# A change to a kernel

A Trainium2 kernel in raw Bass. Each change is traced through the code before it is run; then its result is given, and at the end why.

## The inputs

From the reference program:

~~~python
D_MODEL = 1024
BATCH = 1
SEQ = 256
DEPTH = 2
N_A_LAYERS = DEPTH // 2
N_B_LAYERS = DEPTH - N_A_LAYERS
A_HEADS = 8
A_DK = 128
A_DV = 128
A_KEY_W = A_HEADS * A_DK
A_VAL_W = A_HEADS * A_DV
A_CONV_CH = 2 * A_KEY_W + A_VAL_W
A_IN_W = A_CONV_CH + A_VAL_W + 2 * A_HEADS
CONV_W = 4
CHUNK = 64
B_HEADS = 8
B_DH = 128
B_W = B_HEADS * B_DH
MOBA_BLOCK = 256
MOBA_TOPK = 3
Q_SUB = 32
N_BUCKETS = 32
MAX_DIST = 2048
EPS = 1e-6
N_MIXERS = 2
RET_HEADS = 4
RET_QK_DIM = D_MODEL // RET_HEADS
RET_V_DIM = 2 * D_MODEL // RET_HEADS
RET_QK_WIDTH = RET_HEADS * RET_QK_DIM
RET_WIDTH = RET_HEADS * RET_V_DIM
ROPE_BASE = 10000.0
ATT_HEADS = 16
ATT_HEAD_DIM = 2 * D_MODEL // ATT_HEADS
ATT_WIDTH = ATT_HEADS * ATT_HEAD_DIM
LEFT_CHUNKS = 8
BAND = (LEFT_CHUNKS + 1) * CHUNK
MAX_REL = 2 * CHUNK
N_RET_LAYERS = (DEPTH + 1) // 2
N_ATT_LAYERS = DEPTH // 2
_drawn_inputs = setup_inputs
def setup_inputs(seed=0):
    out = dict(first_inputs(seed))
    for name, value in second_inputs(seed + 1).items():
        if name != "x":
            out[name + "_2"] = value
    return out
def setup_inputs(seed=0):
    import zlib
    import numpy as np
    out = dict(_drawn_inputs(seed))
    spreads = {}
    factors = {'a_norm_g': 4.999,
     'a_out_norm_g': 8.0,
     'kv_norm_g': 8.0,
     'b_norm_g': 8.0,
     'rel_bias': 2.736,
     'final_norm_g': 4.723,
     'att_q_g_2': 7.877,
     'att_k_g_2': 7.725}
    for name, (base, spread) in spreads.items():
        noise = np.random.default_rng([zlib.crc32(name.encode()), seed]).standard_normal(out[name].shape)
        drawn = base * np.exp(spread * noise) if base else spread * noise
        out[name] = jnp.asarray(drawn.astype(out[name].dtype))
    for name, factor in factors.items():
        out[name] = (out[name] * factor).astype(out[name].dtype)
    return out
~~~

## The kernel

This version passes the check below. Parts that the changes do not touch are left out, as marked.

~~~python
import numpy as np
import concourse.bass as bass
from concourse import mybir
from contextlib import ExitStack
P = 128
S = 256
D = 1024
KT = D // P
HEADS = 8
DH = 128
EPS = 1e-6
F32 = mybir.dt.float32
F32R = mybir.dt.float32r
I32 = mybir.dt.int32
U8 = mybir.dt.uint8
ALU = mybir.AluOpType
ACT = mybir.ActivationFunctionType
AX = mybir.AxisListType
NEG = -1e30
COLS = {}
_at = 0
for _name, _n in (("a_norm", 8), ("kv_norm", 8), ("b_norm", 8), ("final_norm", 8), ("norm2", 16), ("ret_gn", 16),
# ... lines 23 to 26 left out
N_COLS = _at
C_IDENT, C_CAUSAL, C_STRICT, C_ONEHOT, N_CONST = 0, 128, 256, 384, 640
LEVELS = 7
N_CHUNKS = 112
RAW = 3
UNITS = 4
ADA_UNITS = 48
JOB_OUT_A, JOB_B, JOB_OUT_B, JOB_C, JOB_OUT_C, JOB_D, JOB_OUT_D, N_JOBS = 16, 20, 36, 40, 64, 68, 100, 104
def chunks_of(job):
    if job < JOB_OUT_C:
        return [job]
    if job < JOB_D:
        return [JOB_OUT_C + 2 * (job - JOB_OUT_C) + h for h in range(2)]
    if job < JOB_OUT_D:
        return [job + 4]
    return [JOB_OUT_D + 4 + 2 * (job - JOB_OUT_D) + h for h in range(2)]
def laid_at(c):
    if c < 12:
        return 3 * (c // 2) + 1 - c % 2 if c < 8 else 3 * (c - 8) + 2
    if JOB_B <= c < JOB_OUT_B:
        return c + (0, 1, -1, 0)[(c - JOB_B) % 4]
    return c
def two_blocks(nc, x_in, wts, ada_w, cols_in, const_in, lmask_in, w_ab, rel_b, rel_d, dtab, pos, out,
               scr_b, scr_d):
    ctx = ExitStack()
    with ctx:
        def sb(name, shape, dt=F32):
            return ctx.enter_context(nc.sbuf_tensor(name, shape, dt))
        def sem(name):
            return ctx.enter_context(nc.semaphore(name))
# ... lines 57 to 62 left out
        early = early_ctx.enter_context(nc.sbuf_tensor("early", [P, 8192], F32))
        early_ctx.close()
        ohi = sb("ohi", [P, 16, S], F32R)
        olo = sb("olo", [P, 16, S], F32R)
        x = sb("x", [P, KT, S])
        ring = sb("ada_ring", [P, 2, KT, 128])
        cols = sb("columns", [P, N_COLS])
        cst = sb("cst", [P, N_CONST])
        ones = sb("ones", [P, P])
        epsc = sb("epsc", [P, 4])
        ident_r = sb("ident_r", [P, P], F32R)
# ... lines 74 to 82 left out
        def col(name, k=0):
            return cols[:, COLS[name] + k:COLS[name] + k + 1]
        def A(at, *shape, parts=P):
            n = int(np.prod(shape))
            v = ar[0:parts, at:at + n]
            if len(shape) == 2:
                v = v.rearrange("p (a b) -> p a b", a=shape[0])
            if len(shape) == 3:
                v = v.rearrange("p (a b c) -> p a b c", a=shape[0], b=shape[1])
            return v
        def E(at, *shape):
            v = early[:, at:at + int(np.prod(shape))]
            if len(shape) == 2:
                v = v.rearrange("p (a b) -> p a b", a=shape[0])
            return v
# ... lines 98 to 145 left out
        ps = [ctx.enter_context(nc.psum_tensor(f"ps{i}", [P, 512], F32)) for i in range(8)]
        pj = [ps[0], ps[1]]
        ssb = ps[2]
        def slot(k):
            return ps[6 + k % 2], turn_free[k % 2], k // 2
        def slot_of_level(lv, g):
            return 2 + 4 * (lv - 1) + g + (0, 0, 1, 1, 2, 3, 4)[lv]
        def slot_of_values(i):
            return slot_of_level((1, 3, 4, 5)[i], 3) + 1
        def left_of(lv):
            return lambda v: v.rearrange("p (a two b) -> p a two b", two=2, b=1 << lv)[:, :, 0, :]
        def v2(b, w=S):
            return b[:, :].rearrange("p (a b) -> p a b", b=w)
        def turned_bank(hh, soft0):
            return ps[(7 if soft0 else 2) if hh else 5][:, 0:3 * P]
        def group_banks(g):
            return (ps[0], ps[1], ps[7], ps[2]) if g % 2 else (ps[3], ps[4], ps[5], ps[6])
# ... lines 163 to 180 left out
        ss_ok_sem = sem("ss_ok")
        ss_read_sem = sem("ss_read")
# ... lines 183 to 265 left out
        def _(sp):
# ... lines 267 to 289 left out
            for n in range(4):
                J = JOB_OUT_D + n
# ... lines 292 to 295 left out
        def _(pool):
            pool.memset(ones[:, :], 1.0).then_inc(ones_ok_sem, 1)
            pool.memset(epsc[:, 0:1], EPS).then_inc(ones_ok_sem, 1)
            pool.memset(epsc[:, 1:2], 1.0).then_inc(ones_ok_sem, 1)
# ... lines 300 to 310 left out
            def ada_unit(u):
                b = ring[:, u % 2, :, :]
                pool.wait_ge(ada_in[u % 2], 16 * (u // 2 + 1))
                pool.tensor_tensor(b, b, sil[:, :].unsqueeze(2).to_broadcast([P, KT, P]), ALU.mult).then_inc(ada_step_sem, 1)
                pool.wait_ge(ada_step_sem, 3 * u + 1)
                pool.tensor_tensor(b[:, 0:4, :], b[:, 0:4, :], b[:, 4:8, :], ALU.add).then_inc(ada_step_sem, 1)
                pool.wait_ge(ada_step_sem, 3 * u + 2)
                pool.tensor_tensor(b[:, 0:2, :], b[:, 0:2, :], b[:, 2:4, :], ALU.add).then_inc(ada_step_sem, 1)
                pool.wait_ge(ada_step_sem, 3 * u + 3)
                if u >= 6:
                    pool.wait_ge(ada_used_sem, u - 5)
                pool.tensor_tensor(ada_sum[:, u % 6, :], b[:, 0, :], b[:, 1, :], ALU.add).then_inc(ada_mul_sem, 1)
# ... lines 323 to 369 left out
                pool.dma_start(bias_d[:, h0:h0 + 8, 0:256], bass.AP(scr_d.tensor, 127 + 512 * h0, [[16 * 512 - 1, P], [512, 8], [1, 256]])).then_inc(bias_ok_sem, 16)
                pool.dma_start(bias_d[:, h0:h0 + 8, 256:384], bass.AP(scr_d.tensor, 255 + 512 * h0, [[16 * 512 - 1, P], [512, 8], [1, 128]])).then_inc(bias_ok_sem, 16)
            pool.wait_ge(bias_ok_sem, 32 + 64)
            pool.memset(bias_d[0:64, :, 192:256], NEG).then_inc(boot_sem, 1)
            pool.memset(bias_d[0:64, :, 320:384], NEG).then_inc(boot_sem, 1)
            for u in range(42, ADA_UNITS):
                ada_unit(u)
        @block.tensor
        def _(pe):
            own_ss = [0]
            def mm(o, l, r, start, stop, skip=True):
                return pe.matmul(o, l, r, start=start, stop=stop, skip_group_check=skip)
            def bank_empty(J):
                if J < 14:
                    pe.wait_ge(conv_ok_sem, max(J - 1, 0))
                else:
                    pe.wait_ge(bank_free[J % 2], max(J // 2 - 6, 0))
            def job(J, form, hi, lo, ready=None, split=None, at={}, heads=2):
                bank = v2(pj[J % 2])
                bank_empty(J)
                cs = chunks_of(J)
                for n, c in enumerate(cs):
                    for half in range(2):
                        unit = 2 * c + half
                        pe.wait_ge(lo_ok_sem, unit + 1)
                        for kk in range(4):
                            k = 4 * half + kk
                            kx = 8 * n + k
                            if kx in at:
                                at[kx]()
                            if split is not None and kx % heads == 0:
                                pe.wait_ge(o_split_sem, split + kx // heads + 1)
                            if ready is not None and n == 0:
                                pe.wait_ge(h_ok_sem, ready + k + 1)
                            for t in range(2):
                                w = slice(t * P, t * P + P)
                                for a, (ws, hs) in enumerate(((whi, hi), (whi, lo), (wlo, hi))):
                                    first = n == 0 and k == 0 and t == 0 and a == 0
                                    last = n == len(cs) - 1 and k == KT - 1 and a == 2
                                    if form == "T":
                                        m = mm(bank[:, t, :], ws[:, unit % UNITS, kk, w], hs[:, kx, :], first, last)
                                    else:
                                        m = mm(bank[:, t, :], hs[:, kx, w], ws[:, unit % UNITS, kk, :], first, last)
                        m.then_inc(w_units_sem, 1)
            def sums(src, n, width, cnt_sem, cnt):
                pe.wait_ge(ss_read_sem, own_ss[0])
                for t in range(n):
                    if cnt_sem is not None:
                        pe.wait_ge(cnt_sem, cnt(t))
                    m = mm(ssb[:, 0:width], ones[:, :], src(t), t == 0, t == n - 1)
                m.then_inc(ss_ok_sem, 1)
                own_ss[0] += 1
            def ada(u):
                if u % 6 == 0:
                    pe.wait_ge(mod_ok_sem, u // 6)
                pe.wait_ge(ada_mul_sem, u + 1)
                mm(ps[7][:, u % 6:u % 6 + 1], ada_sum[:, u % 6, :], ones[:, 0:1], True, True).then_inc(ada_used_sem, 1)
            pe.wait_ge(ones_ok_sem, 6)
            sums(lambda t: xsq_a[:, 4 * (t // 2) + t % 2, :], 4, S, sq_ok_sem, lambda t: t // 2 + 1)
            pe.wait_ge(const_in_sem, 16)
            def key_sums(i):
                pe.wait_ge(ksq_ok_sem, i + 1)
                for hh in range(2):
                    for c in range(2):
                        n = 8 * c + 2 * i + hh
                        m = mm(ps[7][:, n:n + 1], ksq[i % 2][:, hh, c * P:c * P + P], ones[:, 0:1], True, True)
                m.then_inc(ss_col_sem, 1)
            for i in range(4):
                job(2 * i, "T", hhi, hlo, ready=0 if i == 0 else None)
                if i == 0:
                    pe.wait_ge(ab_in_sem, 16)
                    for k in range(KT):
                        m = mm(ps[3][0:16, 0:S], A(6144, 8, 16)[:, k, :], hf_a[:, k, :], k == 0, k == KT - 1)
                    m.then_inc(ab_ok_sem, 1)
                    pe.wait_ge(rel_in_sem, 16)
                    mm(ps[4][0:8, 0:S], A(8192, 8, parts=32), onehot, True, True).then_inc(bias_ps_sem, 1)
                if i == 2:
                    pe.wait_ge(rows_ok_sem, 2)
                    for c in range(2):
                        for r in range(2):
                            m = pe.transpose(ps[5][:, c * 32 + 16 * r:c * 32 + 16 * r + 16], r16[:, r, c * P:c * P + P], ident[0:16, 0:16])
                    m.then_inc(rowsT_ok_sem, 1)
                job(2 * i + 1, "T", hhi, hlo)
                key_sums(i)
            def parts(J, s0, s1):
                for s in range(s0, s1):
                    unit = 2 * J + s // 4
                    if s == 0:
                        bank_empty(J)
                    if s % 4 == 0:
                        pe.wait_ge(lo_ok_sem, unit + 1)
                    for t in range(2):
                        for a, (ws, hs) in enumerate(((whi, hhi), (whi, hlo), (wlo, hhi))):
                            m = mm(v2(pj[J % 2])[:, t, :], ws[:, unit % UNITS, s % 4, t * P:t * P + P], hs[:, s, :],
                                   s == 0 and t == 0 and a == 0, s == KT - 1 and a == 2)
                    if s % 4 == 3:
                        m.then_inc(w_units_sem, 1)
            def decay_rows(p):
                pe.wait_ge(e_ok_sem, max(p - 1, 0))
                if p == 1:
                    pe.wait_ge(bcol_ok_sem, 1)
                for hh in range(2):
                    h = 2 * p + hh
                    m = mm(ps[2 + 3 * (p % 2)][:, hh * S:hh * S + S], ident[0:16, h:h + 1].to_broadcast([16, P]), r16[:, 0, :], hh == 0, False)
                m.then_inc(gb_ok_sem, 1)
            def masked(p):
                pe.wait_ge(eg_ok_sem, p + 1)
                mm(ps[2 + 3 * (p % 2)][:, :], ident_r[:, :], causal_r[:, :].unsqueeze(1).to_broadcast([P, 4, P]), False, True).then_inc(mask_acc_sem, 1)
            def products(p, q):
                pe.wait_ge(silu_ok_sem, 2 * p + 1 + q)
                pe.wait_ge(nt_ok_sem, max(p - 1, 0))
                if p == 1 and q:
                    pe.wait_ge(ce_sem, 1)
                b = ps[3 + q + 3 * (p % 2)]
                for c in range(2):
                    for hh in range(2):
                        o = slice((2 * c + hh) * P, (2 * c + hh) * P + P)
                        sc = slice(c * P, c * P + P)
                        m = mm(b[:, o], kh[:, 2 * p + hh, sc], (qh if q else kh)[:, 2 * p + hh, sc], c == 0 and hh == 0, True)
                m.then_inc(kk_ok_sem, 1)
            pe.wait_ge(ss_read_sem, 1)
# ... lines 491 to 520 left out
            def taken(k):
                b, free, n = slot(k)
                pe.wait_ge(free, n)
                return b
            for lv in range(1, LEVELS):
                J = 9 + lv
                last = lv == LEVELS - 1
                left = left_of(lv)
                for g in range(4):
                    b = ps[2 + g]
                    pe.wait_ge(t_ok_sem, 4 * (lv - 1) + g + 1)
                    for m4 in range(4):
                        o = slice(m4 * 64, m4 * 64 + 64)
                        m = mm(b[:, o], nt[:, 4 * g + m4, :], left(tt[:, 4 * g + m4, :]), m4 == 0, True)
                    m.then_inc(x_ok_sem, 1)
                    b = taken(slot_of_level(lv, g))
# ... lines 537 to 549 left out
                for g in range(4):
# ... lines 551 to 554 left out
                    for m4 in range(4):
                        o = slice(m4 * 64, m4 * 64 + 64)
                        to = slice(256 + m4 * 64, 256 + m4 * 64 + 64)
                        if last:
                            m = mm(b[0:64, to], xs[64:P, g, o], uu[64:P, 4 * g + m4, 64:P], m4 == 0, True)
                        else:
                            m = mm(b[:, to], uu[:, 4 * g + m4, :], xs[:, g, o], m4 == 0, True)
                    m.then_inc(tp_ok_sem, 1)
                parts(J, 4, 8)
            for p in range(4):
                pe.wait_ge(u_ok_sem, p + 1)
                for hh in range(2):
                    m = mm(ps[2 + p][:, hh * P:hh * P + P], uu[:, 4 * p + hh, :], vr[:, 4 * p + hh, :], hh == 0, True)
                m.then_inc(un_ok_sem, 1)
            for p in range(4):
                pe.wait_ge(vn_ok_sem, p + 1)
                for hh in range(2):
                    m = mm(ps[2 + p][:, S + hh * P:S + hh * P + P], kdec[:, 2 * p + hh, :], vn0[:, 2 * p + hh, :], hh == 0, True)
                m.then_inc(st_ok_sem, 1)
            for p in range(4):
                pe.wait_ge(stv_sem, p + 1)
                for hh in range(2):
                    m = mm(ps[2 + p][:, hh * P:hh * P + P], kh[:, 2 * p + hh, P:S], st[:, 2 * p + hh, :], hh == 0, True)
                m.then_inc(ks_ok_sem, 1)
            for p in range(4):
                pe.wait_ge(rhs_ok_sem, p + 1)
                for hh in range(2):
                    m = mm(ps[2 + p][:, S + hh * P:S + hh * P + P], uu[:, 4 * p + 2 + hh, :], vr[:, 4 * p + 2 + hh, :], hh == 0, True)
                m.then_inc(vn1_ok_sem, 1)
            for p in range(5):
                if p < 4:
# ... lines 586 to 594 left out
                    pe.wait_ge(qsq_ok_sem, p + 1)
                    mm(taken(k)[:, :], ones[:, :], qsq[:, 2 * p:2 * p + 2, :], True, False)
                if p:
                    pe.wait_ge(qk_sq_sem, p)
                    mm(slot(29 + p)[0][:, :], ones[:, :], osq[:, 2 * ((p - 1) % 2):2 * ((p - 1) % 2) + 2, :], False, True).then_inc(os_ok_sem, 1)
            for J in range(JOB_OUT_A, JOB_B):
                job(J, "T", ohi, olo, split=0 if J == JOB_OUT_A else None)
            def x_sums(n):
                sums(lambda t: xsq[:, t, :], 8, S, sq_ok_sem, lambda t: 4 * n - 2 + t // 2 + 1)
            def scores(i, soft0, q_ready):
                q_ready()
                pe.wait_ge(t_soft_sem, 2 * (soft0 + i))
                for hh in range(2):
                    mm(ps[3 + hh][:, 0:256], qn[:, hh, P:S], kn[:, hh, :], True, False)
                    m = mm(ps[3 + hh][:, 256:384], qn[:, hh, 0:P], kn[:, hh, 0:P], False, True)
                    m.then_inc(s_ok_sem, 1)
            def attend(J0, pairs, soft0, o0, h_q, h_kv, normed, ready, extra):
                def turn(i):
                    pe.wait_ge(p_soft_sem, soft0 + i + 1)
                    if soft0 == 0:
                        pe.wait_ge(ss_read_sem, own_ss[0])
                    for hh in range(2):
                        if soft0 == 4 and i == 5:
                            pe.wait_ge(mod_ok_sem, 8)
                        if soft0 + i:
                            pe.wait_ge(pT_v_sem, 2 * (soft0 + i) - 1 + hh)
                        for a, c0 in enumerate((256, 0, 128)):
                            m = pe.transpose(turned_bank(hh, soft0)[:, a * P:a * P + P], ts[:, hh, c0:c0 + P], ident)
                        m.then_inc(pT_ok_sem, 1)
                def mix(i):
                    pe.wait_ge(pT_v_sem, 2 * (soft0 + i) + 2)
                    Jv = J0 + 4 * i + 3
                    pe.wait_ge(bank_free[Jv % 2], Jv // 2 - 5)
                    pe.wait_ge(o_split_sem, o0 + i)
                    for hh in range(2):
                        mm(ps[6][:, hh * S:hh * S + S], vs[:, 0, hh * P:hh * P + P], pt[:, hh, 0:256], hh == 0, False)
                        m = mm(ps[6][:, hh * S + P:hh * S + S], vs[:, 1, hh * P:hh * P + P], pt[:, hh, 256:384], False, hh == 1)
                    m.then_inc(o_ok_sem, 1)
                def banks_copied(J):
                    for b in range(2):
                        pe.wait_ge(bank_free[b], J // 2 + (2 if b == 0 else 1) - 6)
                for i in range(pairs):
                    J = J0 + 4 * i
                    h_1, h_2 = (h_kv, h_q) if normed else (h_q, h_kv)
                    job(J, "T", *h_q, ready=ready[0] if i == 0 else None)
                    extra(J)
                    job(J + 1, "T", *h_1)
                    extra(J + 1)
                    if i:
                        turn(i - 1)
                    if normed:
                        sums(lambda t: sqb[:, 0:2, :], 1, 512, qk_sq_sem, lambda t: 4 + 2 * i + 1)
                    job(J + 2, "T", *h_2, ready=ready[1] if i == 0 and not normed else None)
                    extra(J + 2)
                    if i:
                        mix(i - 1)
                    if normed:
                        sums(lambda t: sqb[:, 2:4, :], 1, 512, qk_sq_sem, lambda t: 4 + 2 * i + 2)
                    job(J + 3, "S", *h_kv)
                    extra(J + 3)
                    if normed:
                        scores(i, soft0, lambda: pe.wait_ge(qk_ok_sem, 2 * i + 2))
                    else:
                        scores(i, soft0, lambda: banks_copied(J))
                return lambda: turn(pairs - 1), lambda: mix(pairs - 1)
            x_sums(1)
            def ada_b(J):
                if J >= 24:
                    ada(J - 24)
            turn_last, mix_last = attend(JOB_B, 4, 0, 4, (ohi[:, 8:16, :], olo[:, 8:16, :]), (hhi, hlo), False, (8, 16), ada_b)
            for J in range(JOB_OUT_B, JOB_C):
                if J == JOB_OUT_B:
                    job(J, "T", ohi, olo, split=4, at={4: turn_last, 6: mix_last})
                else:
                    job(J, "T", ohi, olo)
                if J < JOB_OUT_B + 3:
                    ada(2 * J - 60)
                    ada(2 * J - 59)
            x_sums(2)
            def mix_c(h):
                for Jv in (JOB_C + 6 * h + 4, JOB_C + 6 * h + 5):
                    pe.wait_ge(bank_free[Jv % 2], Jv // 2 - 5)
                pe.wait_ge(sd_ok_sem, h + 1)
                pe.wait_ge(o_split_sem, 8 + h)
                for t in range(4):
                    b = ps[3 + t // 2]
                    c0 = (t % 2) * S
                    mm(b[:, c0:c0 + S], vs[:, 0, t * P:t * P + P], sd[:, 0:256], t % 2 == 0, False)
                    m = mm(b[:, c0 + P:c0 + S], vs[:, 1, t * P:t * P + P], sd[:, 256:384], False, t % 2 == 1)
                m.then_inc(o_ok_sem, 1)
            def sums_c(h):
                sums(lambda t: sq4[:, t, :], 4, S, o_sq_sem, lambda t: h + 1)
            def ada_c(J):
                if J >= JOB_C + 3:
                    ada(J - 25)
            for h in range(4):
                J = JOB_C + 6 * h
                job(J, "T", hhi, hlo, ready=24 if h == 0 else None)
                ada_c(J)
                if h:
                    mix_c(h - 1)
                job(J + 1, "T", hhi, hlo)
                ada_c(J + 1)
                job(J + 2, "T", hhi, hlo)
                ada_c(J + 2)
                if h:
                    sums_c(h - 1)
                else:
                    sums(lambda t: xsq[:, 6 + t, :], 2, S, m1_add_sem, lambda t: 2)
                pe.wait_ge(rope_ok_sem, 2 * h + 2)
                pe.wait_ge(sd_ok_sem, h)
                for kt in range(2):
                    mm(ps[5][:, 0:256], kn[:, kt, 0:P], qn[:, kt, :], kt == 0, False)
                    m = mm(ps[5][:, 256:384], kn[:, kt, P:S], qn[:, kt, P:S], False, kt == 1)
                m.then_inc(sc_ok_sem, 1)
                job(J + 3, "T", hhi, hlo)
                ada_c(J + 3)
                job(J + 4, "S", hhi, hlo)
                ada_c(J + 4)
                job(J + 5, "S", hhi, hlo)
                ada_c(J + 5)
            def last_sums():
                sums_c(3)
                for u in range(39, 42):
                    ada(u)
            mix_c(3)
            for J in range(JOB_OUT_C, JOB_D):
                if J == JOB_OUT_C:
                    job(J, "T", ohi, olo, split=8, at={8: last_sums}, heads=4)
                else:
                    job(J, "T", ohi, olo)
            x_sums(3)
            def ada_d(J):
                if J == 91:
                    pe.wait_ge(pT_v_sem, 18)
                    for u in range(42, ADA_UNITS):
                        ada(u)
            turn_last, mix_last = attend(JOB_D, 8, 4, 12, (hhi, hlo), (hhi, hlo), True, (32, 32), ada_d)
            for J in range(JOB_OUT_D, N_JOBS):
                if J == JOB_OUT_D:
                    job(J, "T", ohi, olo, split=12, at={8: turn_last, 12: mix_last})
                else:
                    job(J, "T", ohi, olo)
        @block.scalar
        def _(act):
            ss_n = [0]
            def ln_exp_set():
                act.add_instruction(mybir.InstLoadActFuncSet(name=nc.get_next_instruction_name(), act_func_set_id=6, ins=[], outs=[]))
            def high(c):
                if c >= N_CHUNKS:
                    return
                for half in range(2):
                    unit = 2 * c + half
                    act.wait_ge(raw_in[c % RAW], 16 * (c // RAW + 1))
                    act.wait_ge(w_units_sem, max(unit + 1 - UNITS, 0))
                    act.wait_ge(lo_ok_sem, max(unit + 1 - UNITS, 0))
                    act.activation(whi[:, unit % UNITS, :, :], raw[:, c % RAW, 4 * half:4 * half + 4, :], ACT.Copy).then_inc(hi_ok_sem, 1)
            def at_job(J):
                for c in chunks_of(J):
                    high(c + 1)
                act.wait_ge(w_units_sem, 2 * chunks_of(J)[-1] + 2)
            def bank(J):
                return v2(pj[J % 2])
            def bank_taken(e, J):
                e.wait_ge(bank_free[J % 2], J // 2 - 5)
            def rsqrt(dst, width, scale):
                ss_n[0] += 1
                act.wait_ge(ss_ok_sem, ss_n[0])
                act.activation(dst, ssb[:, 0:width] if len(dst.shape) == 2 else v2(ssb), ACT.Ln, scale=scale, bias=epsc[:, 0:1]).then_inc(ss_read_sem, 1)
                act.wait_ge(ss_read_sem, ss_n[0])
                act.activation(dst, dst, ACT.Exp, scale=-0.5).then_inc(rs_ok_sem, 1)
            def split_h(prep, src, dst, shift=None, tiles=range(KT)):
                for t in tiles:
                    act.wait_ge(hf_ok_sem, {0: 0, 3: 12, 4: 20}[prep] + t + 1)
                    if shift is None:
                        act.activation(dst[:, t, :], src[:, t, :], ACT.Copy).then_inc(hh_ok_sem, 1)
                    else:
                        act.activation(dst[:, t, :], src[:, t, :], ACT.Identity, bias=shift(t)).then_inc(hh_ok_sem, 1)
            def square_x(J0, gain=None):
                for n in range(4):
                    J = J0 + n
                    for c in chunks_of(J):
                        if n or c > chunks_of(J0)[0] or J0 == JOB_OUT_A:
                            high(c + 1)
                    bank_taken(act, J)
                    if gain is None:
                        act.activation(xsq[:, 2 * n:2 * n + 2, :], x[:, 2 * n:2 * n + 2, :], ACT.Square).then_inc(sq_ok_sem, 1)
                    else:
                        for t in (2 * n, 2 * n + 1):
                            m = act.activation(xsq[:, t, :], x[:, t, :], ACT.Square, scale=gain(t))
# ... lines 785 to 796 left out
            def conv_to(J):
                if J < 8:
                    return (qh if J % 2 else kh)[:, 2 * (J // 2):2 * (J // 2) + 2, :]
                return vsil[J % 2]
            def first_tap(J):
                k, i = (1 - J % 2, J // 2) if J < 8 else (2, J - 8)
                act.wait_ge(w_units_sem, 2 * J + 2)
                if J >= 10:
                    act.wait_ge(vT_ok_sem, J - 9)
                for t in range(2):
                    m = act.activation(conv_to(J)[:, t, :], bank(J)[:, t, :], ACT.Copy, scale=col("conv", 4 * (8 * k + 2 * i + t) + 3))
                m.then_inc(tap_ok_sem, 1)
            def silu(J):
                act.wait_ge(conv_ok_sem, J + 1)
                act.activation(conv_to(J), conv_to(J), ACT.Silu).then_inc(silu_ok_sem, 1)
            def key_square(i):
                act.wait_ge(silu_ok_sem, 2 * i + 1)
                act.wait_ge(ss_col_sem, max(i - 1, 0))
                act.activation(ksq[i % 2], kh[:, 2 * i:2 * i + 2, :], ACT.Square).then_inc(ksq_ok_sem, 1)
# ... lines 816 to 844 left out
            def state_decay(p):
                act.wait_ge(gb_ok_sem, p + 1)
                act.wait_ge(nt_ok_sem, max(p - 1, 0))
                act.activation(eg[p % 2], v2(ps[2 + 3 * (p % 2)])[:, :, P:S], ACT.Exp).then_inc(eg_ok_sem, 1)
            def decay(p):
                act.wait_ge(mask_acc_sem, p + 1)
                act.wait_ge(bias_col_sem, 1)
                for c in range(2):
                    for hh in range(2):
                        n = 8 * c + 2 * p + hh
                        m = act.activation(ee[p % 2][:, 2 * c + hh, :], v2(ps[2 + 3 * (p % 2)])[:, hh, c * P:c * P + P], ACT.Exp, bias=hc[:, 3, n:n + 1])
                m.then_inc(e_ok_sem, 1)
# ... lines 857 to 868 left out
            def gate_z(J):
                i = J - 12
                act.wait_ge(w_units_sem, 2 * J + 2)
                act.activation(zt[:, 2 * i:2 * i + 2, :], bank(J), ACT.Silu).then_inc(bank_free[J % 2], 1)
            for lv in range(1, LEVELS):
                J = 9 + lv
# ... lines 875 to 898 left out
            def out_norm(p):
                p2 = slice(2 * (p % 2), 2 * (p % 2) + 2)
                b, free, n = slot(30 + p)
                act.wait_ge(os_ok_sem, p + 1)
                act.wait_ge(o_split_sem, max(p - 1, 0))
                act.activation(ors[:, p2, :], v2(b), ACT.Ln, scale=1.0 / DH, bias=epsc[:, 2:3]).then_inc(free, 1)
                act.wait_ge(free, n + 1)
                act.activation(ors[:, p2, :], ors[:, p2, :], ACT.Exp, scale=-0.5).then_inc(ors_ok_sem, 1)
# ... lines 907 to 915 left out
            def attend(J0, pairs, soft0, v0, normed):
                def soft(i):
                    si = soft0 + i
                    for hh in range(2):
                        act.wait_ge(m_ok_sem, 2 * si + hh + 1)
                        for a, (c0, c1) in enumerate(((0, 256), (256, 384))):
                            k = 2 * hh + a
                            m = act.activation(ts[:, hh, c0:c1], ts[:, hh, c0:c1], ACT.Exp, bias=sm[:, 0, k:k + 1], accum_out=sm[:, 1, k:k + 1])
                        m.then_inc(e_soft_sem, 1)
                def turned(i):
                    for hh in range(2):
                        act.wait_ge(pT_ok_sem, 2 * (soft0 + i) + hh + 1)
                        act.activation(pt[:, hh, :], turned_bank(hh, soft0), ACT.Copy).then_inc(pT_v_sem, 1)
                def split_c(J, n=2):
                    for c in chunks_of(J)[:n]:
                        high(c + 1)
                for i in range(pairs):
                    J = J0 + 4 * i
# ... lines 934 to 987 left out
            rsqrt(rsb[:, 0, :], S, 1.0 / D)
            for dst, gain in ((ohi[:, 8:16, :], "b_norm"), (hhi, "kv_norm")):
                for t in range(KT):
                    act.wait_ge(hf_ok_sem, 8 + t // 2 + 1)
                    act.activation(dst[:, t, :], hf[:, t, :], ACT.Copy, scale=col(gain, t)).then_inc(hh_ok_sem, 1)
            high(JOB_B + 2)
            attend(JOB_B, 4, 0, 4, False)
            square_x(JOB_OUT_B, gain=lambda t: gq[:, t:t + 1])
            ln_exp_set()
            high(JOB_C + 1)
# ... lines 998 to 1001 left out
            act.activation(rsb[:, 1, :], rsb[:, 1, :], ACT.Exp, scale=-0.5).then_inc(rs_ok_sem, 1)
            split_h(3, hf, hhi, shift=lambda t: mod[:, t:t + 1])
            for n in range(4):
                act.activation(xsq[:, 2 * n:2 * n + 2, :], x[:, 2 * n:2 * n + 2, :], ACT.Square).then_inc(m1_sq_sem, 1)
            for h in range(5):
                J = JOB_C + 6 * h
# ... lines 1008 to 1042 left out
            rsqrt(rsb[:, 0, :], S, 1.0 / D)
            split_h(4, hf, hhi, shift=lambda t: mod[:, 24 + t:25 + t])
            attend(JOB_D, 8, 4, 12, True)
            for c in range(chunks_of(JOB_OUT_D)[1], N_CHUNKS):
                high(c + 1)
        @block.vector
        def _(dve):
            steps = [0]
            def own(ins):
                steps[0] += 1
                ins.then_inc(dve_own_sem, 1)
            rs_n = [0]
            def low(c):
                if c >= N_CHUNKS:
                    return
                for half in range(2):
                    unit = 2 * c + half
                    dve.wait_ge(hi_ok_sem, unit + 1)
                    dve.tensor_tensor(wlo[:, unit % UNITS, :, :], raw[:, c % RAW, 4 * half:4 * half + 4, :],
                                      whi[:, unit % UNITS, :, :].bitcast(F32), ALU.subtract).then_inc(lo_ok_sem, 1)
            def lows(J):
                for c in chunks_of(J):
                    low(c + 1)
            def sums_done(J):
                dve.wait_ge(w_units_sem, 2 * chunks_of(J)[-1] + 2)
            def bank(J):
                return v2(pj[J % 2])
            def next_rs():
                rs_n[0] += 1
                dve.wait_ge(rs_ok_sem, rs_n[0])
            def wide(v, n):
                return v.unsqueeze(1).to_broadcast([P, n, v.shape[-1]])
            def prepare(prep, gain, shift, f, rs, hi, lo, between=None, after=3):
                def lo_part(t):
                    dve.wait_ge(hh_ok_sem, 8 * prep + t + 1)
                    if shift is None:
                        dve.tensor_tensor(lo[:, t, :], f[:, t, :], hi[:, t, :].bitcast(F32), ALU.subtract).then_inc(h_ok_sem, 1)
                    else:
                        dve.scalar_tensor_tensor(out=lo[:, t, :], in0=f[:, t, :], scalar=shift(t), in1=hi[:, t, :].bitcast(F32), op0=ALU.add, op1=ALU.subtract).then_inc(h_ok_sem, 1)
# ... lines 1082 to 1089 left out
            def split_o(src, tile, n):
                dve.wait_ge(dve_own_sem, steps[0])
                r = slice(tile, tile + n)
                own(dve.tensor_copy(ohi[:, r, :], src))
                dve.wait_ge(dve_own_sem, steps[0])
                return dve.tensor_tensor(olo[:, r, :], src, ohi[:, r, :].bitcast(F32), ALU.subtract)
            dve.wait_ge(cols_in_sem, 16)
            for t in range(2):
                dve.wait_ge(xsq_ok_sem, 2 * t + 2)
                dve.tensor_tensor(xsq_a[:, 4 * t:4 * t + 2, :], xsq_a[:, 4 * t:4 * t + 2, :], xsq_a[:, 4 * t + 2:4 * t + 4, :], ALU.add).then_inc(sq_ok_sem, 1)
            next_rs()
            prepare(0, lambda t: col("a_norm", t), None, hf_a, rs_a, hhi, hlo, between=lambda: low(0), after=0)
            def conv(J):
                k, i = (1 - J % 2, J // 2) if J < 8 else (2, J - 8)
# ... lines 1104 to 1115 left out
            def take_mod(i):
                dve.wait_ge(ada_used_sem, 6 * i + 6)
                a0 = COLS["ada_b"] + 6 * i
                dve.tensor_tensor(mod[:, 6 * i:6 * i + 6], ps[7][:, 0:6], cols[:, a0:a0 + 6], ALU.add).then_inc(mod_ok_sem, 1)
            def take_values(i):
                b, free, n = slot(slot_of_values(i))
                dve.wait_ge(vT_ok_sem, i + 1)
                for c in range(2):
                    for hh in range(2):
                        k = 8 * c + 2 * i + hh
                        m = dve.tensor_scalar(vr[:, 4 * i + 2 * c + hh, :], b[:, (2 * c + hh) * P:(2 * c + hh) * P + P], hc[:, 4, k:k + 1], None, ALU.mult)
                m.then_inc(free, 1)
# ... lines 1128 to 1160 left out
            def pair_matrices(p):
                b4 = slice(4 * p, 4 * p + 4)
                bk, bq = ps[3 + 3 * (p % 2)], ps[4 + 3 * (p % 2)]
                dve.wait_ge(kk_ok_sem, 2 * p + 2)
                dve.wait_ge(eg_ok_sem, p + 1)
                dve.tensor_tensor(qe[:, 2 * p:2 * p + 2, :], qh[:, 2 * p:2 * p + 2, P:S], eg[p % 2], ALU.mult)
                dve.wait_ge(e_ok_sem, p + 1)
                dve.tensor_copy(ecol[:, 2 * p:2 * p + 2], ee[p % 2][:, 0:2, P - 1]).then_inc(ecol_ok_sem, 1)
                dve.scalar_tensor_tensor(out=nt[:, b4, :], in0=v2(bk, P), scalar=-1.0, in1=ee[p % 2], op0=ALU.mult, op1=ALU.mult)
                dve.tensor_tensor(qkd[:, b4, :], v2(bq, P), ee[p % 2], ALU.mult).then_inc(nt_ok_sem, 1)
# ... lines 1171 to 1179 left out
            def take_rows(lv, g):
                dve.wait_ge(tp_ok_sem, 4 * lv + g + 1)
                n = 1 << lv
                T = tt[:, 4 * g:4 * g + 4, :].rearrange("p g c -> p (g c)").rearrange("p (a two b) -> p a two b", two=2, b=n)[:, :, 0, :]
                if lv:
                    new = ps[2 + g][:, 256:512].rearrange("p (a b) -> p a b", b=n)
                else:
                    new = ps[2 + g][:, :].rearrange("p (a two b) -> p a two b", two=2, b=1)[:, :, 0, :]
                dve.copy_predicated(T, lmask[:, lv, :].rearrange("p (a b) -> p a b", b=n), new).then_inc(t_ok_sem, 1)
# ... lines 1189 to 1231 left out
            def add_x(J0, gate=None, before_last=None):
                for n in range(4):
                    J = J0 + n
# ... lines 1235 to 1247 left out
            def attend(J0, pairs, soft0, bias, normed, modded):
                def scores_in(i):
                    si = soft0 + i
                    for hh in range(2):
                        dve.wait_ge(s_ok_sem, 2 * si + hh + 1)
                        dve.wait_ge(pT_ok_sem, max(2 * si + hh - 1, 0))
                        own_ts = dve.scalar_tensor_tensor(out=ts[:, hh, :], in0=ps[3 + hh][:, 0:384], scalar=DH ** -0.5, in1=bias[:, 2 * i + hh, :], op0=ALU.mult, op1=ALU.add)
                        own_ts.then_inc(t_soft_sem, 1)
                        dve.wait_ge(t_soft_sem, 2 * si + hh + 1)
                        for a, (c0, c1) in enumerate(((0, 256), (256, 384))):
                            m = dve.tensor_reduce(sm[:, 0, 2 * hh + a:2 * hh + a + 1], ts[:, hh, c0:c1], AX.X, ALU.max, negate=True)
                        m.then_inc(m_ok_sem, 1)
                def scale_p(i):
                    for hh in range(2):
                        dve.wait_ge(e_soft_sem, 2 * (soft0 + i) + hh + 1)
                        dve.wait_ge(p_soft_sem, soft0 + i)
                        own(dve.reciprocal(sm[:, 2, 2 * hh:2 * hh + 2], sm[:, 1, 2 * hh:2 * hh + 2]))
                        dve.wait_ge(dve_own_sem, steps[0])
                        for a, (c0, c1) in enumerate(((0, 256), (256, 384))):
                            m = dve.tensor_scalar(ts[:, hh, c0:c1], ts[:, hh, c0:c1], sm[:, 2, 2 * hh + a:2 * hh + a + 1], None, ALU.mult)
                    m.then_inc(p_soft_sem, 1)
                def finish(i):
                    dve.wait_ge(o_ok_sem, soft_o + i + 1)
                    dve.wait_ge(o_split_sem, soft_o + i)
                    Jz = J0 + 4 * i + (2 if normed else 1)
                    dve.wait_ge(bank_free[Jz % 2], Jz // 2 - 5)
                    own(dve.tensor_tensor(of[:, :, :], v2(ps[6]), zs[:, 2 * (i % 2):2 * (i % 2) + 2, :], ALU.mult))
                    split_o(of[:, :, :], 2 * i, 2).then_inc(o_split_sem, 1)
                soft_o = 4 if not normed else 12
                for i in range(pairs):
                    J = J0 + 4 * i
                    if i:
                        lows(J)
                        scores_in(i - 1)
                        scale_p(i - 1)
                    if normed or i:
                        lows(J + 1)
                    if not normed and i == 2:
                        take_mod(0)
                    lows(J + 2)
                    if normed:
                        next_rs()
                        dve.wait_ge(s_ok_sem, 2 * (soft0 + i))
                        dve.scalar_tensor_tensor(out=qn[:, :, :], in0=qraw[:, :, :], scalar=col("att_q"), in1=rsb[:, 0:2, :], op0=ALU.mult, op1=ALU.mult).then_inc(qk_ok_sem, 1)
                    lows(J + 3)
                    if normed:
                        next_rs()
                        dve.scalar_tensor_tensor(out=kn[:, :, :], in0=kraw[:, :, :], scalar=col("att_k"), in1=rsb[:, 2:4, :], op0=ALU.mult, op1=ALU.mult).then_inc(qk_ok_sem, 1)
                    if i:
                        finish(i - 1)
                    if i in modded:
                        take_mod(modded[i])
                scores_in(pairs - 1)
                scale_p(pairs - 1)
                low(chunks_of(J0 + 4 * pairs)[0] + 1)
                finish(pairs - 1)
# ... lines 1304 to 1306 left out
            def lo_of(prep, t, gain, hi, lo):
                dve.wait_ge(hh_ok_sem, 8 * prep + t + 1)
                dve.scalar_tensor_tensor(out=lo[:, t, :], in0=hf[:, t, :], scalar=col(gain, t), in1=hi[:, t, :].bitcast(F32), op0=ALU.mult, op1=ALU.subtract).then_inc(h_ok_sem, 1)
            for n in range(4):
                dve.tensor_tensor(hf[:, 2 * n:2 * n + 2, :], x[:, 2 * n:2 * n + 2, :], wide(rsb[:, 0, :], 2), ALU.mult).then_inc(hf_ok_sem, 1)
                if n:
                    for t in (2 * n - 2, 2 * n - 1):
                        lo_of(1, t, "b_norm", ohi[:, 8:16, :], olo[:, 8:16, :])
            for t in (6, 7):
                lo_of(1, t, "b_norm", ohi[:, 8:16, :], olo[:, 8:16, :])
            for t in range(KT):
                lo_of(2, t, "kv_norm", hhi, hlo)
# ... lines 1319 to 1321 left out
            def scaled_gain(l):
                own(dve.scalar_tensor_tensor(out=gsc[:, 8 * l:8 * l + 8], in0=mod[:, 24 * l + 8:24 * l + 16], scalar=1.0, in1=cols[:, COLS["norm2"] + 8 * l:COLS["norm2"] + 8 * l + 8], op0=ALU.add, op1=ALU.mult))
            def gains_of_c():
                take_mod(2)
                dve.wait_ge(mod_ok_sem, 3)
                scaled_gain(0)
                dve.wait_ge(dve_own_sem, steps[0])
                own(dve.tensor_tensor(gfin[:, :], gsc[:, 0:8], cols[:, COLS["final_norm"]:COLS["final_norm"] + 8], ALU.mult))
            add_x(JOB_OUT_B, before_last=gains_of_c)
            low(JOB_C + 1)
            next_rs()
            prepare(3, lambda t: gfin[:, t:t + 1], lambda t: mod[:, t:t + 1], hf, rsb[:, 1, :], hhi, hlo)
            def final_x(t):
                own(dve.scalar_tensor_tensor(out=x[:, t, :], in0=x[:, t, :], scalar=col("final_norm", t), in1=rsb[:, 2, :], op0=ALU.mult, op1=ALU.mult))
# ... lines 1336 to 1352 left out
            for h in range(4):
                J = JOB_C + 6 * h
# ... lines 1355 to 1401 left out
            next_rs()
            prepare(4, lambda t: gsc[:, 8 + t:9 + t], lambda t: mod[:, 24 + t:25 + t], hf, rsb[:, 0, :], hhi, hlo)
            dve.wait_ge(bias_ok_sem, 96)
            dve.wait_ge(boot_sem, 2)
            attend(JOB_D, 8, 4, A(bias_at, 16, 384), True, {5: 7})
            dve.wait_ge(mod_ok_sem, 8)
            add_x(JOB_OUT_D, gate=40)
# ... lines 1409 to 1436 left out
def laid_out(z):
    def split(w, rows0, cols0):
        return w[rows0:rows0 + D, cols0:cols0 + 256].reshape(KT, P, 256).transpose(1, 0, 2).reshape(P, KT * 256)
    chunks = []
    w = z["a_w_in"][0]
    for i in range(4):
        for k in range(3):
            chunks.append(split(w, 0, 1024 * k + 256 * i))
    for i in range(4):
        chunks.append(split(w, 0, 3 * 1024 + 256 * i))
    for n in range(4):
        chunks.append(split(z["a_w_out"][0], 0, 256 * n))
    for i in range(4):
        chunks.append(split(z["b_w_in"][0], 0, 256 * i))
        chunks.append(split(z["w_kv"], 0, 256 * i))
        chunks.append(split(z["b_w_in"][0], 0, 1024 + 256 * i))
        chunks.append(split(z["w_kv"], 0, 1024 + 256 * i))
    for n in range(4):
        chunks.append(split(z["b_w_out"][0], 0, 256 * n))
    w = z["ret_w_in_2"][0]
    for h in range(4):
        for c0 in (256 * h, 1024 + 256 * h, 4096 + 512 * h, 4096 + 512 * h + 256, 2048 + 512 * h, 2048 + 512 * h + 256):
            chunks.append(split(w, 0, c0))
    for n in range(4):
        for hf in range(2):
            chunks.append(split(z["ret_w_out_2"][0], D * hf, 256 * n))
    w = z["att_w_in_2"][0]
    for i in range(8):
        for c0 in (0, 2048, 6144, 4096):
            chunks.append(split(w, 0, c0 + 256 * i))
    for n in range(4):
        for hf in range(2):
            chunks.append(split(z["att_w_out_2"][0], D * hf, 256 * n))
    ada = []
    for l in range(2):
        for u in range(24):
            ada.append(z["ada_w_2"][l][:, 128 * u:128 * u + 128].reshape(KT, P, 128).transpose(1, 0, 2).reshape(P, KT * 128))
    def down(v):
        return v.reshape(-1, P).T
# ... lines 1476 to 1497 left out
def kernel(**inputs):
# ... lines 1499 to 1503 left out
    aps = [nc.dram_tensor(k, v.shape, mybir.dt.from_np(v.dtype), kind="ExternalInput").ap() for k, v in arrays.items()]
    out = nc.dram_tensor("out_t", (P, KT, S), F32, kind="ExternalOutput").ap()
    scr_b = nc.dram_tensor("bias_rows_b", (P, 8, 512), F32, kind="Internal").ap()
    scr_d = nc.dram_tensor("bias_rows_d", (P, 16, 512), F32, kind="Internal").ap()
# ... lines 1508 to 1513 left out
~~~

## The check

Each version is built for the chip and then run in the instruction-level simulator with its race detector on. The run must end, and the outputs must be finite and agree with the reference within bounds. A version can fail by a data race, a semaphore race, a deadlock, NaN or inf, wrong values, a read of memory that it has not written, or a refusal by the build. The simulator fills memory that was never written with NaN and refuses most reads of bytes that still belong to an earlier tile.

## Change 1, to the kernel above

~~~diff
--- before.py
+++ after.py
@@ -424,8 +424,13 @@
                     pe.wait_ge(mod_ok_sem, u // 6)
                 pe.wait_ge(ada_mul_sem, u + 1)
                 mm(ps[7][:, u % 6:u % 6 + 1], ada_sum[:, u % 6, :], ones[:, 0:1], True, True).then_inc(ada_used_sem, 1)
+            def keep_warm(n):
+                for _ in range(n):
+                    mm(ps[2][:, S:S + P], ones[:, :], ones[:, :], True, True)
             pe.wait_ge(ones_ok_sem, 6)
+            keep_warm(16)
             sums(lambda t: xsq_a[:, 4 * (t // 2) + t % 2, :], 4, S, sq_ok_sem, lambda t: t // 2 + 1)
+            keep_warm(14)
             pe.wait_ge(const_in_sem, 16)
             def key_sums(i):
                 pe.wait_ge(ksq_ok_sem, i + 1)
@@ -658,19 +663,21 @@
                         scores(i, soft0, lambda: banks_copied(J))
                 return lambda: turn(pairs - 1), lambda: mix(pairs - 1)
             x_sums(1)
+            keep_warm(18)
             def ada_b(J):
                 if J >= 24:
                     ada(J - 24)
             turn_last, mix_last = attend(JOB_B, 4, 0, 4, (ohi[:, 8:16, :], olo[:, 8:16, :]), (hhi, hlo), False, (8, 16), ada_b)
             for J in range(JOB_OUT_B, JOB_C):
                 if J == JOB_OUT_B:
-                    job(J, "T", ohi, olo, split=4, at={4: turn_last, 6: mix_last})
+                    job(J, "T", ohi, olo, split=4, at={4: lambda: (keep_warm(10), turn_last()), 6: lambda: (mix_last(), keep_warm(6))})
                 else:
                     job(J, "T", ohi, olo)
                 if J < JOB_OUT_B + 3:
                     ada(2 * J - 60)
                     ada(2 * J - 59)
             x_sums(2)
+            keep_warm(26)
             def mix_c(h):
                 for Jv in (JOB_C + 6 * h + 4, JOB_C + 6 * h + 5):
                     pe.wait_ge(bank_free[Jv % 2], Jv // 2 - 5)
@@ -720,10 +727,11 @@
             mix_c(3)
             for J in range(JOB_OUT_C, JOB_D):
                 if J == JOB_OUT_C:
-                    job(J, "T", ohi, olo, split=8, at={8: last_sums}, heads=4)
+                    job(J, "T", ohi, olo, split=8, at={8: last_sums, 12: lambda: keep_warm(10)}, heads=4)
                 else:
                     job(J, "T", ohi, olo)
             x_sums(3)
+            keep_warm(10)
             def ada_d(J):
                 if J == 91:
                     pe.wait_ge(pT_v_sem, 18)
~~~

### Trace

1. The diff, hunk by hunk.
- New helper `keep_warm(n)`: n fp32 matmuls, ones by ones, into `ps[2][:, S:S + P]` (columns 256:384), start and stop True, with no wait and no increment.
- `keep_warm(16)` goes before the first `sums`, `keep_warm(14)` after it.
- `keep_warm(18)` goes after `x_sums(1)`.
- In `JOB_OUT_B`, 10 go before `turn_last()` at kx 4 and 6 after `mix_last()` at kx 6.
- `keep_warm(26)` goes after `x_sums(2)`.
- In `JOB_OUT_C`, 10 go at kx 12; another 10 follow `x_sums(3)`.

2. Operands. `ones` is [128,128] F32 in SBUF, and the output is 128 fp32 columns of one 2 KiB bank, so the shape is legal. `ones` is set by `pool.memset(ones[:, :], 1.0).then_inc(ones_ok_sem, 1)`, and `pe.wait_ge(ones_ok_sem, 6)` precedes the first call. No semaphore count changes, so a hang cannot come from the added lines.

3. First call, 16 matmuls. Does anything else use `ps[2]` yet? `sums` is its first printed user, and it follows on the same queue. The PSUM page of the Trainium skill says MATMULs start and complete in program order, so `sums` starts afterwards with `t == 0` as start. This place is clean.

4. Do the cleared bits spoil a sum? A start matmul clears the whole bank's bits over the quadrants written, here all four. Each call stands after a complete `sums` group, or outside any group on `ps[2]`; the job groups open at kx 4, 6 and 12 live in `pj`, which is `ps[0]` or `ps[1]`. Data in columns 0:256 stays. Values survive.

5. Second call, 14 matmuls right after `sums`. The last of four sums matmuls carries `m.then_inc(ss_ok_sem, 1)`, so `ss_ok_sem` becomes 1. ScalarE's `rsqrt` does `act.wait_ge(ss_ok_sem, ss_n[0])` with 1, then reads `ssb[:, 0:width]`, which is `ps[2][:, 0:256]`, on 128 partitions, and raises `ss_read_sem` at its end. On the PE queue the next instruction is the first warm matmul into `ps[2][:, 256:384]`. Is there a wait on `ss_read_sem` in between? The only printed ones are inside a later `sums`, inside `turn`, and `pe.wait_ge(ss_read_sem, 1)` after the first projection jobs. None lies between. The read and the 14 writes are therefore unordered.

6. Do disjoint columns excuse it? The bytes are disjoint, 0:256 against 256:384. The PSUM page of the Trainium skill, however, makes the bank and 32-partition quadrant the unit: a TensorE write beside a ScalarE read there collides even at disjoint columns, and the reader may get wrong data. All four quadrants are shared. The check counts a PSUM bank conflict among data races. Nothing closes this place.

7. `x_sums(1)` then 18: it sums eight tiles, raises `ss_ok_sem`, and the same Ln read of `ssb` by `rsqrt(rsb[:, 0, :], S, 1.0 / D)` follows, with no wait on PE. The pattern of step 5 recurs. `x_sums(2)` with 26 and `x_sums(3)` with 10 have the same form; the read after the former is in lines left out, the latter is the printed `rsqrt` before `split_h(4, ...)`.

8. `JOB_OUT_B`, kx 4. `turned_bank(1, 0)` is `ps[2][:, 0:384]`, overlapping the warm columns. Could the warm writes hit the copy for pair 2? `mix(2)` ran earlier with `pe.wait_ge(pT_v_sem, 2 * (soft0 + i) + 2)`, that is 6, so both copies of pair 2 are done. `turn_last` then overwrites in PE order. At kx 6, `mix_last` waits for 8 before the six matmuls. Both are closed.

9. `JOB_OUT_C`, kx 12. `last_sums` runs at kx 8 and raises `ss_ok_sem`; 4 × 6 job matmuls and `ada(39..41)` follow. At kx 12 the `at` call stands before the `o_split_sem` wait of that kx; the waits at kx 8 ask only for 11, head 2. No read of head 3's sums is thereby shown finished; its reader is in lines left out.

10. Weighing. Values, bits and operands hold, and the `JOB_OUT_B` places are guarded. The earliest fault is the second call: ScalarE reads `ps[2]` while TensorE writes that bank, ordered by nothing. Because the Ln is released by the matmul just ahead of the 14 writes, overlap is likely on ordinary schedules. A detector that compared bytes alone would let it through, and that is the main doubt. The forecast is a data race by PSUM bank conflict.

Verdict before the run: it fails with a data race (chance of passing: 30 in 100).

### Result

The version failed with a data race.

~~~text
PsumBankConflict: PSUM bank conflict (core 0): Activation READ(ps2) and the earlier PE WRITE(ps2) both use PSUM bank 2, partitions 0-31, and nothing orders them: the earlier instruction is PE instruction #30 and engine Activation is only synchronized with PE instructions through #20.
Prior Instruction I-923 :  PE Matmult out=[dt.float32@ps2_set+256:[[512, 128], [1, 128]]] in=[dt.float32@ones_set:[[128, 128], [1, 128]], dt.float32@ones_set:[[128, 128], [1, 128]]] start_tensor_calc=True stop_tensor_calc=True tile_size=(128, 128) tile_position=(0, 0) 
Current Instruction I-8010 : ACT Activation wait:S[ss_ok]>=1 out=[dt.float32@arena_set+16384:[[18432, 128], [1, 256]]] in=[dt.float32@ps2_set:[[512, 128], [1, 256]], dt.float32@epsc_set:[[4, 128], [1, 1]], 0.0009765625, 0] func=ActivationFunctionType.Ln  update:S[ss_read]++1
~~~

## Trying a fix

Step 5 found this fault: the earlier write to `ps2_set+256`, PE instruction #30, belongs to `keep_warm(14)`, and the Activation instruction is the Ln read behind `wait:S[ss_ok]>=1`, synchronized with PE only through #20. The helper lacks the `ss_read_sem` wait that `sums` has; placing it there also mends steps 7 and 9.

~~~diff
--- before.py
+++ after.py
@@ -426,4 +426,5 @@
                 mm(ps[7][:, u % 6:u % 6 + 1], ada_sum[:, u % 6, :], ones[:, 0:1], True, True).then_inc(ada_used_sem, 1)
             def keep_warm(n):
+                pe.wait_ge(ss_read_sem, own_ss[0])
                 for _ in range(n):
                     mm(ps[2][:, S:S + P], ones[:, :], ones[:, :], True, True)
~~~

Every warm group now starts after the Ln read of the newest sums, for which `own_ss[0]` is the count; the first call waits for 0. No deadlock is expected: the next job matmul behind each call needs that read's result anyway through `h_ok_sem` or `o_split_sem`. The `JOB_OUT_B` calls were already guarded. The remaining risk is a second reader of `ssb` in left-out lines, after `x_sums(2)` or `sums_c(3)`, that `ss_read_sem` does not cover; this seems unlikely. Chance of passing: 88 in 100.

The patched version passed the check.

The run confirms that the wait in `keep_warm` closes the reported conflict and that the run ends; the patched version was not run on a chip. The patch cures the fault. Where the newest Ln read is not yet done, it gives up the overlap of the warm group with that read, and PE waits there without filler. The first call waits for 0, and at the two `JOB_OUT_B` calls the wait is already met. That no second reader of `ssb` escapes `ss_read_sem` was a guess at left-out lines, and no run tested steps 7 and 9 alone.

## Why change 1 failed

The deciding rule is on the PSUM page of the Trainium skill: accesses conflict by bank and 32-partition quadrant, even at different addresses. Before the change, `pe.wait_ge(ss_read_sem, 1)` after the first projection jobs, the `ss_read_sem` wait inside `turn` after `x_sums(1)`, and elsewhere in the printed code the wait at the head of the next `sums` put PE's next writes to `ps[2]` after the Ln.

A chip could be harmed too, where the two accesses overlap in time: that page reports a collision error, with the reader mostly getting wrong data.

The trace in hindsight. Step 5 decided it, with step 6 supplying the bank rule. The result settles the doubt in step 10: the checker compares banks, not bytes alone. The repeats in steps 7 and 9 were not reported in the failing version, since the check stopped at the earlier conflict. Step 7's reader after `x_sums(2)` and step 9's reader of head 3's sums rest on left-out lines.

To carry over. When filler matmuls are added after a group whose semaphore releases another engine's access to PSUM, check that their output lies in a different PSUM bank or in other 32-partition quadrants, or that they wait for that access to finish; disjoint columns of one bank in the same quadrant do not separate them.
